# A change to a kernel

A Trainium2 kernel in Tile. Each change is traced through the code before it is run; then its result is given, and at the end why.

## The inputs

From the reference program:

~~~python
D_MODEL = 2048
BATCH = 1
SEQ = 256
DEPTH = 2
DEC_BATCH = 8
DEC_SEQ = 4
PAST_LEN = 2048
PAGE_SIZE = 128
S5_WIDTH = D_MODEL // 2
CONV_WIDTH = D_MODEL - S5_WIDTH
S5_GROUP_CH = 16
S5_GROUPS = S5_WIDTH // S5_GROUP_CH
S5_STATE = 64
IN_COLS = S5_WIDTH + 2 * CONV_WIDTH
CONV_K = 31
D_FF = (11 * D_MODEL) // 4
FFN_K = 3
PE_DIM = 256
LN_EPS = 1e-5
DT_MIN = 1e-3
DT_MAX = 1e-1
ALPHA = (2.0 * DEPTH) ** 0.25
BETA = (8.0 * DEPTH) ** -0.25
kernel_name = "hymba_s5_conformer_convffn_deepnorm_step"
~~~

The reference program's inputs, by name, type and shape:

~~~text
x_prompt: float32 [1, 256, 2048]
x_sample: float32 [8, 4, 2048]
state_s5_re: float32 [2, 8, 64, 64]
state_s5_im: float32 [2, 8, 64, 64]
cache_conv: float32 [2, 8, 30, 1024]
cache_ffn_conv: float32 [2, 8, 2, 11264]
p_prompt: float32 [2, 1, 256, 256]
p_sample: float32 [2, 8, 4, 256]
w_in: float32 [2, 2048, 3072]
s5_lam_re: float32 [2, 64, 64]
s5_lam_im: float32 [2, 64, 64]
s5_log_dt: float32 [2, 64]
s5_b_re: float32 [2, 64, 64, 16]
s5_b_im: float32 [2, 64, 64, 16]
s5_c_re: float32 [2, 64, 16, 64]
s5_c_im: float32 [2, 64, 16, 64]
s5_d: float32 [2, 64, 16]
s5_w_glu: float32 [2, 1024, 1024]
conv_w: float32 [2, 31, 1024]
conv_b: float32 [2, 1024]
conv_ln_g: float32 [2, 1024]
conv_ln_b: float32 [2, 1024]
w_out: float32 [2, 2048, 2048]
ln1_g: float32 [2, 2048]
ln1_b: float32 [2, 2048]
ffn_w_up: float32 [2, 2048, 11264]
ffn_conv_w: float32 [2, 3, 11264]
ffn_conv_b: float32 [2, 11264]
ffn_w_down: float32 [2, 5632, 2048]
ln2_g: float32 [2, 2048]
ln2_b: float32 [2, 2048]
pe_w: float32 [2, 256, 2048]
pe_w_gate: float32 [2, 2048, 2048]
ln3_g: float32 [2, 2048]
ln3_b: float32 [2, 2048]
~~~

## The kernel

This version passes the check below. Parts that the changes do not touch are left out, as marked.

~~~python
from contextlib import ExitStack
import concourse.bass as bass
import concourse.tile as tile
from concourse import mybir
from concourse.masks import make_identity
F32 = mybir.dt.float32
F32R = mybir.dt.float32r
I32 = mybir.dt.int32
AF = mybir.ActivationFunctionType
OP = mybir.AluOpType
P = 128
DM = 2048
KD = DM // P
SEQ = 256
NB = 8
NT = 4
TOK = SEQ + NB * NT
DEPTH = 2
GROUPS = 64
ST = 64
CIN = 16
NPAIR = GROUPS // 2
S5C = 8
CVC = 8
CK = 31
FF = 44
FH = (15, 15, 14)
PEK = 2
EPS = 1e-5
ALPHA = (2.0 * DEPTH) ** 0.25
CW = 30 + SEQ + 1
CS = CK - 1 + NT + 1
CBW = CW + NB * CS
STW = CBW - 3
EW = 2 + SEQ + NB * 6
TG = TOK // 3
UB = 8
SB = 8
SPLIT_AHEAD = 2
RAW_BUFS = 4
SUB_BUFS = 5
LO_BUFS = 4
S5_RATE = 2800.0
LOOK = 1
PRM = {}
# ... lines 46 to 51 left out
NPRM = _o
EPARTS = ((0, 1, 2), (3, 4, 5), (6, 7), (8, 9, 10), (11, 12, 13), (14, 15))
def _order(mat, ms, ks, g):
    ms, ks = list(ms), list(ks)
    out = [(mat, k, m) for k in ks for m in ms[:g]]
    for m in ms[g:]:
        out += [(mat, k, m) for k in ks]
    return out
def layer_phases():
    ph = [("u0", _order("w_in", range(4), range(KD), 4))]
# ... lines 62 to 86 left out
PHASES = layer_phases()
NBLK = sum(len(b) for _, b in PHASES)
NUNIT = NBLK // UB
assert NUNIT * UB == NBLK
class Core:
    def __init__(self, tc, a, ctx):
        self.tc, self.nc, self.a, self.ctx = tc, tc.nc, a, ctx
        self.bg = []
        self.lz, self.lz_n = None, 0
        self.pos = 0
        self.next_dma = 0
        self.next_hi = 0
        self.next_lo = 0
        self.raw = {}
        self.sub = {}
        self.nblk = DEPTH * NBLK
    def stream_dma(self, upto):
        upto = min(upto, self.nblk // UB - 1)
        while self.next_dma <= upto:
            u = self.next_dma
            t = self.wp.tile([P, UB * P], F32, tag="wraw", name="wraw", bufs=RAW_BUFS)
            self.nc.sync.dma_start(t, self.a["wts"][u])
            self.raw[u] = t
            self.next_dma += 1
    def stream_hi(self, upto):
        upto = min(upto, self.nblk // SB - 1)
        while self.next_hi <= upto:
            s = self.next_hi
            self.stream_dma(s + 1)
            hi = self.wp.tile([P, SB * P], F32R, tag="whi", name="whi", bufs=SUB_BUFS)
            self.nc.scalar.activation(hi, self.raw[s], AF.Copy)
            self.sub[s] = [hi]
            self.next_hi += 1
    def stream_lo(self, upto):
        upto = min(upto, self.nblk // SB - 1)
        while self.next_lo <= upto:
            s = self.next_lo
            self.stream_hi(s)
            lo = self.wp.tile([P, SB * P], F32R, tag="wlo", name="wlo", bufs=LO_BUFS)
            self.nc.vector.tensor_tensor(lo, self.raw.pop(s), self.sub[s][0].bitcast(F32), OP.subtract)
            self.sub[s].append(lo)
            self.next_lo += 1
            self.stream_dma(s + RAW_BUFS)
    def next_block(self):
        s, o = divmod(self.pos, SB)
        if o == 0:
            self.stream_hi(s + SPLIT_AHEAD + 1)
            self.stream_lo(s + SPLIT_AHEAD)
            self.sub.pop(s - 1, None)
            self.tick()
        hi, lo = self.sub[s]
        self.pos += 1
        return hi[:, o * P:(o + 1) * P], lo[:, o * P:(o + 1) * P]
    def start(self, gen, rate):
        b = [gen, rate, 0.0]
        self.bg.append(b)
        return b
    def tick(self):
        for b in list(self.bg):
            b[2] = min(b[2] + b[1], 2 * b[1])
            while b[2] > 0 and self.step(b):
                pass
    def step(self, b):
        try:
            cost = next(b[0])
        except StopIteration:
            if b in self.bg:
                self.bg.remove(b)
            return False
        if cost is None:
            return False
        b[2] -= cost
        return True
    def finish(self, b):
        while b in self.bg:
            self.step(b)
    def pipeline(self, n, stages):
        last = max(d for d, _ in stages)
        for t in range(n + last):
            for d, f in stages:
                if 0 <= t - d < n:
                    f(t - d)
            if t >= last:
                yield
    def lazy(self, gen):
        self.lz, self.lz_n = gen, 0
    def need(self, k):
        while self.lz is not None and self.lz_n <= k + LOOK:
            try:
                next(self.lz)
                self.lz_n += 1
            except StopIteration:
                self.lz = None
    def acc_tile(self):
        return self.ps.tile([P, 512], F32, tag="acc", name="acc", bufs=5)
# ... lines 182 to 184 left out
        for _, k, m in blocks:
            tot[m] = tot.get(m, 0) + 1
            seen[m] = 0
        for _, k, m in blocks:
# ... lines 189 to 200 left out
    def ln_begin(self, n):
        return {"n": n, "i": 0}
    def ln_tile(self, tag, bufs=1):
        return self.lp.tile([P, TOK], F32, tag=tag, name=tag, bufs=bufs)
    def ln_banks(self, st, n):
        if st["n"] != DM:
            return [self.acc_tile() for _ in range(n)]
        t = self.ps.tile([P, 2, 512], F32, tag="two", name="lnp", bufs=1)
        return [t[:, i] for i in range(n)]
    def ln_acc(self, st, v):
        nc = self.nc
        i = st["i"]
        if i == 0:
            cps = self.ln_banks(st, 1)[0]
            nc.tensor.matmul(cps[:, :TOK], self.ones_1, v, start=True, stop=True)
            st["c"], st["s1"], st["s2"] = self.ln_tile("ln_c"), self.ln_tile("ln_s1"), self.ln_tile("ln_s2")
            nc.scalar.activation(st["c"], cps[:, :TOK], AF.Copy, scale=1.0 / P)
        nc.vector.tensor_tensor(v, v, st["c"], OP.subtract)
        if i == 0:
            nc.scalar.activation(st["s2"], v, AF.Square)
            st["v0"] = v
        else:
            q = self.ln_tile("ln_q", 2)
            nc.scalar.activation(q, v, AF.Square)
            nc.vector.tensor_tensor(st["s1"], st["v0"] if i == 1 else st["s1"], v, OP.add)
            nc.vector.tensor_tensor(st["s2"], st["s2"], q, OP.add)
        st["i"] += 1
    def ln_finish(self, st, fill=None, keep=False):
# ... lines 229 to 231 left out
        V = nc.vector
# ... lines 233 to 240 left out
        q, h, y, t = [self.lp.tile([TG, 3], F32, tag=f"ln_n{k}", name=f"ln_n{k}", bufs=1) for k in range(4)]
        yi = self.lp.tile([TG, 3], I32, tag="ln_ni", name="ln_ni", bufs=1)
# ... lines 243 to 245 left out
        V.tensor_scalar(h, q, 0.5, None, op0=OP.mult)
        V.tensor_scalar(yi, q.bitcast(I32), 1, None, op0=OP.logical_shift_right)
        V.tensor_scalar(yi, yi, -1.0, 1597463007.0, op0=OP.mult, op1=OP.add)
        V.tensor_copy(y, yi.bitcast(F32))
        for _ in range(4):
# ... lines 251 to 254 left out
        dg = self.lp.tile([TG, 3, TG], F32, tag="ln_dg", name="ln_dg", bufs=1)
# ... lines 256 to 266 left out
    def ln_sub(self, st, v):
        nc = self.nc
        nc.vector.tensor_tensor(v, v, st["md"], OP.subtract)
    def ln_scale(self, st, v):
        t = self.ln_tile("ln_d", 2)
        self.nc.vector.tensor_tensor(t, v, st["r"], OP.mult)
        return t
    def split_hi(self, k, src, scale=1.0):
        self.nc.scalar.activation(self.xh[k], src, AF.Copy, scale=scale)
    def split_lo(self, k, src, scale=1.0):
        if scale == 1.0:
            self.nc.vector.tensor_tensor(self.xl[k], src, self.xh[k].bitcast(F32), OP.subtract)
        else:
            self.nc.vector.scalar_tensor_tensor(self.xl[k], src, scale, self.xh[k].bitcast(F32),
                                                op0=OP.mult, op1=OP.subtract)
    def split_x(self, k, src, scale=1.0):
        self.split_hi(k, src, scale)
        self.split_lo(k, src, scale)
    def xs(self, k):
        self.need(k)
        return self.xh[k], self.xl[k]
    def prm(self, name, i):
        if name in ("ln3_g", "ln3_b"):
            return self.ln3[:, self.layer, int(name == "ln3_b"), i:i + 1]
        o = PRM[name] + i
        return self.par[:, o:o + 1]
    def ln_layer(self, st, which, fill=None):
        nc = self.nc
        self.ln_finish(st, fill)
        gb = [(self.prm(f"ln{which}_g", m), self.prm(f"ln{which}_b", m)) for m in range(KD)]
        def norm(m):
            t = self.ln_scale(st, self.x32[m])
            g, b = gb[m]
            nc.scalar.activation(self.xh[m], t, AF.Identity, bias=b, scale=g)
            nc.scalar.activation(self.x32[m], t, AF.Identity, bias=b, scale=g)
        def low(m):
            nc.vector.tensor_tensor(self.xl[m], self.x32[m], self.xh[m].bitcast(F32), OP.subtract)
        self.lazy(self.pipeline(KD, ((0, lambda m: self.ln_sub(st, self.x32[m])), (1, norm), (3, low))))
    def setup(self, mp):
        nc, a = self.nc, self.a
        C = DEPTH * NPAIR
        V = nc.vector
        slots = []
        def slot():
            n = len(slots)
            t = mp.tile([P, 2 * TOK], F32, tag="sA" if n % 2 else "sB", name="su", bufs=5)
            slots.append(t)
            return t
        cur = [None, 9]
        def tl(w=C):
            k = -(-w // C)
            if cur[1] + k > 9:
                cur[0], cur[1] = slot(), 0
            o = cur[1] * C
            cur[1] += k
            return cur[0][:, o:o + w]
        par = tl(3 * C)
        nc.sync.dma_start(par, a["s5par"])
        lr, li, ld = par[:, 0:C], par[:, C:2 * C], par[:, 2 * C:3 * C]
        dt, x1, th, em1, s1 = tl(), tl(), tl(), tl(), tl()
        MG = 12582912.0
        def exp_parts(x, y, n, r, acc, si):
            V.tensor_scalar(y, x, -87.0, 88.0, op0=OP.max, op1=OP.min)
            V.tensor_scalar(n, y, 1.4426950408889634, MG, op0=OP.mult, op1=OP.add)
            V.tensor_scalar(n, n, -MG, None, op0=OP.add)
            V.scalar_tensor_tensor(r, n, -0.693145751953125, y, op0=OP.mult, op1=OP.add)
            V.scalar_tensor_tensor(r, n, -1.4286068203094172e-06, r, op0=OP.mult, op1=OP.add)
            V.tensor_scalar(acc, r, 1.0 / 40320.0, None, op0=OP.mult)
            for f in (5040.0, 720.0, 120.0, 24.0, 6.0, 2.0, 1.0):
                V.scalar_tensor_tensor(acc, acc, 1.0 / f, r, op0=OP.add, op1=OP.mult)
            V.tensor_scalar(si.bitcast(I32), n, 127.0, 8388608.0, op0=OP.add, op1=OP.mult)
            return acc, si
        w = [tl() for _ in range(5)]
        p, s = exp_parts(ld, *w)
        V.scalar_tensor_tensor(dt, p, 1.0, s, op0=OP.add, op1=OP.mult)
        V.tensor_tensor(x1, lr, dt, OP.mult)
        V.tensor_tensor(th, li, dt, OP.mult)
        yield 2000.0
        C1 = 0.159149169921875
        C2 = 0.15915494309189535 - C1
        thl, t1, t2, f = tl(), tl(), tl(), tl()
        thr = mp.tile([P, C], F32R, tag="yw", name="thr", bufs=1)
        V.tensor_copy(thr, th)
        thh = thr.bitcast(F32)
        V.tensor_tensor(thl, th, thh, OP.subtract)
        V.tensor_scalar(t1, thh, C1, None, op0=OP.mult)
        V.tensor_scalar(t2, t1, MG, -MG, op0=OP.add, op1=OP.add)
        V.tensor_tensor(t1, t1, t2, OP.subtract)
        V.tensor_scalar(t2, thh, C2, None, op0=OP.mult)
        V.scalar_tensor_tensor(t2, thl, 0.15915494309189535, t2, op0=OP.mult, op1=OP.add)
        V.tensor_tensor(f, t1, t2, OP.add)
        V.tensor_scalar(t2, f, MG, -MG, op0=OP.add, op1=OP.add)
        V.tensor_tensor(f, f, t2, OP.subtract)
        V.tensor_scalar(f, f, 0.49999997, -0.5, op0=OP.min, op1=OP.max)
        V.tensor_scalar(t1, f, 4294967296.0, None, op0=OP.mult)
        V.tensor_copy(self.fint, t1)
        yield 1700.0
        p, s = exp_parts(x1, *w)
        V.scalar_tensor_tensor(self.mag, p, 1.0, s, op0=OP.add, op1=OP.mult)
        V.tensor_tensor(em1, p, s, OP.mult)
        V.tensor_scalar(s1, s, -1.0, None, op0=OP.add)
        V.tensor_tensor(em1, em1, s1, OP.add)
        yield 2000.0
        sn, sh, cm, cs = tl(), tl(), tl(), tl()
        nc.scalar.activation(sn, f, AF.Sin, scale=6.283185307179586)
        nc.scalar.activation(sh, f, AF.Sin, scale=3.141592653589793)
        V.scalar_tensor_tensor(cm, sh, -2.0, sh, op0=OP.mult, op1=OP.mult)
        V.tensor_scalar(cs, cm, 1.0, None, op0=OP.add)
        V.tensor_tensor(self.abr, self.mag, cs, OP.mult)
        V.tensor_tensor(self.abi, self.mag, sn, OP.mult)
        nr, den, qr, qi = tl(), tl(), tl(), tl()
        V.tensor_tensor(nr, em1, cs, OP.mult)
        V.tensor_tensor(nr, nr, cm, OP.add)
# ... lines 380 to 387 left out
        V.tensor_tensor(qi, self.abi, lr, OP.mult)
        V.tensor_tensor(t1, nr, li, OP.mult)
        V.tensor_tensor(qi, qi, t1, OP.subtract)
        V.tensor_tensor(qi, qi, den, OP.mult)
        yield 2500.0
        tp = self.ps.tile([P, 512], F32, tag="one", name="tp", bufs=1)
        qt = mp.tile([C, 2, P], F32, tag="y5", name="qt", bufs=1)
        for i, q in enumerate((qr, qi)):
            nc.tensor.transpose(tp[:C, i * P:(i + 1) * P], q, self.ident)
        V.tensor_copy(qt, tp[:C, :2 * P].rearrange("p (i x) -> p i x", i=2))
        for i in range(2):
            nc.sync.dma_start(self.q_d[i], qt[:, i])
        mask2 = tl(2)
        nc.sync.dma_start(mask2, a["mask2"])
        assert len(slots) <= 5
        HC = S5C // 2
        W = HC * ST
        for l in range(DEPTH):
            for z in range(2):
                bt, qb, bb, w1 = slot(), slot(), slot(), slot()
                bt = bt[:, :2 * W].rearrange("p (i x) -> p i x", i=2)
                qb = qb[:, :2 * W].rearrange("p (i c s) -> p i c s", i=2, c=HC)
                bb = bb[:, :2 * W].rearrange("p (i x) -> p i x", i=2)
                w1 = w1[:, :W]
                nc.sync.dma_start(bt, a["s5b"][l][:, :, z * W:(z + 1) * W])
                for i in range(2):
                    src = self.q_d[i].rearrange("(l c x) y -> l c (x y)", l=DEPTH, c=S5C)[l]
                    src = src.rearrange("c (g p) -> g c p", g=8)[:, z * HC:(z + 1) * HC]
                    for g in range(8):
                        nc.sync.dma_start(qb[CIN * g:CIN * g + CIN, i],
                                          src[g:g + 1].to_broadcast([CIN, HC, ST]))
                qf = qb.rearrange("p i c s -> p i (c s)")
                V.tensor_tensor(bb[:, 0], qf[:, 0], bt[:, 0], OP.mult)
                V.tensor_tensor(w1, qf[:, 1], bt[:, 1], OP.mult)
                V.tensor_tensor(bb[:, 0], bb[:, 0], w1, OP.subtract)
                V.tensor_tensor(bb[:, 1], qf[:, 0], bt[:, 1], OP.mult)
                V.tensor_tensor(w1, qf[:, 1], bt[:, 0], OP.mult)
                V.tensor_tensor(bb[:, 1], bb[:, 1], w1, OP.add)
                yield 2000.0
                for gs in range(2):
                    bm = slot()[:, :2 * W].rearrange("p (c i s) -> p c i s", c=HC, i=2)
                    for i in range(2):
                        V.tensor_scalar(bm[:, :, i], bb[:, i].rearrange("p (c s) -> p c s", c=HC),
                                        mask2[:, gs:gs + 1], None, op0=OP.mult)
                    for i in range(2):
                        o = (2 * i + gs) * ST
                        nc.sync.dma_start(self.bm_d[l, z * HC:(z + 1) * HC, :, o:o + ST].rearrange("c p x -> p c x"),
                                          bm[:, :, i])
                yield 800.0
    def tables(self, l):
        nc = self.nc
        for i in range(NPAIR):
            col = l * NPAIR + i
            ph = self.tp.tile([P, TOK], I32, tag="ph", name="ph", bufs=1)
            pc = self.tp.tile([P, TOK], I32, tag="pc", name="pc", bufs=1)
            tb = self.tp.tile([P, 2, TOK], F32, tag="tb", name="tb", bufs=1)
            nc.gpsimd.tensor_tensor(ph, self.tix, self.fint[:, col:col + 1].to_broadcast([P, TOK]), OP.mult)
            nc.gpsimd.tensor_tensor(pc, ph, self.quart.to_broadcast([P, TOK]), OP.add)
            sc = 6.283185307179586 / 4294967296.0
            nc.scalar.activation(tb[:, 1], ph, AF.Sin, scale=sc)
            nc.scalar.activation(tb[:, 0], pc, AF.Sin, scale=sc)
            nc.sync.dma_start(self.tab_d[l, i], tb.rearrange("p a t -> p (a t)"))
            self.tabn[l] = i + 1
            yield 1400.0
    def s5(self, l, mp):
        nc, a = self.nc, self.a
        V, G = nc.vector, nc.gpsimd
        if l == 0:
            yield from self.setup(mp)
        tabs = self.tables(l)
        def tab_upto(i):
            while self.tabn[l] <= min(i, NPAIR - 1):
                next(tabs)
        tab_upto(1)
        fin = mp.tile([P, NPAIR, 2, 9], F32, name="fin", tag="fin")
        h0 = mp.tile([P, NPAIR, 2, NB], F32, name="h0", tag="stb", bufs=2)
        ah = fin[:, :, :, 0:NB]
        hw = mp.tile([P, NPAIR, NB], F32, name="hw", tag="y5")
        nc.sync.dma_start(h0, a["h0"][l])
        sl = slice(l * NPAIR, (l + 1) * NPAIR)
        shp = [P, NPAIR, NB]
        ar = self.abr[:, sl].rearrange("p (c o) -> p c o", o=1).to_broadcast(shp)
        ai = self.abi[:, sl].rearrange("p (c o) -> p c o", o=1).to_broadcast(shp)
        G.tensor_tensor(ah[:, :, 0], h0[:, :, 0], ar, OP.mult)
        G.tensor_tensor(hw, h0[:, :, 1], ai, OP.mult)
        G.tensor_tensor(ah[:, :, 0], ah[:, :, 0], hw, OP.subtract)
        G.tensor_tensor(ah[:, :, 1], h0[:, :, 1], ar, OP.mult)
        G.tensor_tensor(hw, h0[:, :, 0], ai, OP.mult)
        G.tensor_tensor(ah[:, :, 1], ah[:, :, 1], hw, OP.add)
        loads, bus = {}, {}
        def load(i):
            if i >= NPAIR:
                return
            c, q = divmod(i, 4)
            tab_upto(i + 3)
            tb = mp.tile([P, 2, TOK], F32, tag="stb", name="stb", bufs=2)
            nc.sync.dma_start(tb.rearrange("p a t -> p (a t)"), self.tab_d[l, i])
            nc.sync.dma_start(self.bpad[q][32 * q:32 * q + 32], self.bm_d[l, c, 32 * q:32 * q + 32])
            loads[i] = tb
        def decay(i):
            d0 = mp.tile([P, 2 * TOK], F32, tag="sd0", name="sd0", bufs=1)
            col = l * NPAIR + i
            nc.scalar.activation(d0.rearrange("p (r t) -> p r t", r=2),
                                 self.mask01.to_broadcast([P, 2, TOK]), AF.Copy, scale=self.mag[:, col:col + 1])
            return d0
        def inject(i):
            c, q = divmod(i, 4)
            bu = self.ps.tile([P, 2, 512], F32, tag="two", name="bu", bufs=1)
            for r in range(2):
                nc.tensor.matmul(bu[:, r, :TOK], self.bpad[q][:, r * P:(r + 1) * P], self.u32[c],
                                 start=True, stop=True)
            return bu
        def out_mat(c):
            ct = mp.tile([P, 3, P], F32, tag="sct", name="sct", bufs=1)
            nc.sync.dma_start(ct[:, 0:2], a["s5c"][l, c])
            nc.scalar.activation(ct[:, 2], ct[:, 0], AF.Copy, scale=-1.0)
            nc.scalar.activation(ct[:, 1], ct[:, 1], AF.Copy, scale=-1.0)
            return ct
        def project(c, ct, hs):
            y = self.ps.tile([P, 512], F32, tag="one", name="y", bufs=1)
            for j, (w, s, r) in enumerate(((0, 1, 0), (1, 1, 1), (1, 0, 0), (2, 0, 1))):
                for z in range(4):
                    nc.tensor.matmul(y[32 * z:32 * z + 32, :TOK], ct[:, w, 32 * z:32 * z + 32],
                                     hs[z][s][:, r], start=(j == 0), stop=(j == 3),
                                     tile_position=(0, 32 * z))
            return y
        def gelu(c, y):
            u = self.u32[c]
            y5 = mp.tile([P, TOK], F32, tag="y5", name="y5", bufs=1)
            w = mp.tile([P, TOK], F32, tag="yw", name="yw", bufs=1)
            V.scalar_tensor_tensor(y5, u, self.prm("s5_d", c), y[:, :TOK], op0=OP.mult, op1=OP.add)
            nc.scalar.activation(w, y5, AF.Square)
            V.tensor_scalar(w, w, 0.044715, 1.0, op0=OP.mult, op1=OP.add)
            V.tensor_tensor(w, w, y5, OP.mult)
            nc.scalar.activation(w, w, AF.Tanh, scale=0.7978845608028654)
            V.scalar_tensor_tensor(u, w, 1.0, y5, op0=OP.add, op1=OP.mult)
            self.gdone.append(c)
        def last(t):
            return t[:, SEQ - 1:TOK:NT]
        load(0)
        load(1)
        d0 = decay(0)
        while 0 not in self.u_ready:
            yield None
        bu = inject(0)
        yield 100.0
        hs, prev = [], None
        for i in range(NPAIR):
            c, q = divmod(i, 4)
            tb = loads.pop(i)
            if q == 0:
                ct = out_mat(c) if prev is None else None
            shp = [P, 2, TOK]
            cosb = tb[:, 0:1].to_broadcast(shp)
            sinb = tb[:, 1:2].to_broadcast(shp)
            A = mp.tile(shp, F32, tag="sA", name="sA", bufs=5)
            B = mp.tile(shp, F32, tag="sB", name="sB", bufs=5)
            V.tensor_tensor(A, bu[:, :, :TOK], cosb, OP.mult)
            V.tensor_tensor(B, bu[:, :, :TOK], sinb, OP.mult)
            V.tensor_tensor(A[:, 0], A[:, 0], B[:, 1], OP.add)
            V.tensor_tensor(A[:, 1], A[:, 1], B[:, 0], OP.subtract)
            first = A[:, :, SEQ:TOK].rearrange("p r (b t) -> p r b t", t=NT)[:, :, :, 0]
            V.tensor_tensor(first, first, ah[:, i], OP.add)
            if i + 1 < NPAIR:
                while (i + 1) // 4 not in self.u_ready:
                    yield None
                bu = inject(i + 1)
            yield 2200.0
            if prev is not None:
                y = project(*prev)
                ct = out_mat(c)
            Af = A.rearrange("p r t -> p (r t)")
            V.tensor_tensor_scan(Af, d0, Af, 0.0, OP.mult, OP.add)
            if i + 1 < NPAIR:
                d0 = decay(i + 1)
            V.tensor_tensor(B, A, cosb, OP.mult)
            V.tensor_tensor(A, A, sinb, OP.mult)
            load(i + 2)
            G.tensor_tensor(fin[:, i, 0], last(B[:, 0]), last(A[:, 1]), OP.subtract)
            G.tensor_tensor(fin[:, i, 1], last(A[:, 0]), last(B[:, 1]), OP.add)
            hs.append((A, B))
            yield 2050.0
            if prev is not None:
                gelu(prev[0], y)
                prev = None
                yield 1400.0
            if q == 3:
                prev, hs = (c, ct, hs), []
        gelu(prev[0], project(*prev))
        nc.sync.dma_start(a["fin"][l], fin)
    def mixer(self, l, ph):
        nc, a = self.nc, self.a
        V = nc.vector
        with self.tc.tile_pool(name="mx", bufs=1) as mp:
            self.u32 = [mp.tile([P, TOK], F32, name=f"u32_{c}", tag=f"u32_{c}") for c in range(S5C)]
            cvo = [mp.tile([P, TOK], F32, name=f"cvo_{c}", tag=f"cvo_{c}") for c in range(CVC)]
            self.u_ready, self.gdone = set(), []
            scan = self.start(self.s5(l, mp), S5_RATE)
            def ev_u(m, acc):
                nc.scalar.activation(self.u32[m], acc, AF.Copy)
                self.u_ready.add(m)
            self.run(ph["u0"], self.xs, ev_u)
            cst = self.ln_begin(CVC * P)
            stacks, cbuf = {}, {}
            def stack(j):
                cb = cbuf.pop(j)
                out = []
                for b in range(4):
                    t = mp.tile([P, STW], F32, tag="stack", name="stack", bufs=4)
                    for s in range(4):
                        nc.sync.dma_start(t[32 * s:32 * s + 32], cb[32 * b:32 * b + 32, s:s + STW])
                    out.append(t)
                nc.sync.dma_start(a["convo"][l, j], cb)
                cw = mp.tile([P, 4, 8, 32], F32, tag="cw", name="cw", bufs=1)
                nc.sync.dma_start(cw, a["convw"][l, j])
                stacks[j] = (out, cw)
            def window(t, off):
                w = t[:, off:off + (NB - 1) * CS + NT]
                return bass.AP(tensor=w.tensor, offset=w.offset, ap=[list(w.ap[0]), [CS, NB], [1, NT]])
            def conv(j):
                st, cw = stacks.pop(j)
                o = self.ps.tile([P, 512], F32, tag="one", name="cvps", bufs=1)
                for k in range(8):
                    for b in range(4):
                        nc.tensor.matmul(o[32 * b:32 * b + 32, :SEQ], cw[:, b, k], st[b][:, 4 * k:4 * k + SEQ],
                                         start=(k == 0), stop=False, tile_position=(0, 32 * b))
                    for b in range(4):
                        nc.tensor.matmul(o[32 * b:32 * b + 32, SEQ:TOK], cw[:, b, k], window(st[b], CW + 4 * k),
                                         start=False, stop=(k == 7), tile_position=(0, 32 * b))
                nc.scalar.activation(cvo[j], o[:, :TOK], AF.Identity, bias=self.prm("conv_b", j))
                self.ln_acc(cst, cvo[j])
            for j in range(CVC):
                cb = mp.tile([P, CBW], F32, tag="cbuf", name="cbuf", bufs=1)
                nc.sync.dma_start(cb, a["convi"][l, j])
                cbuf[j] = cb
                part = {}
                def ev(m, acc):
                    t = mp.tile([P, TOK], F32, tag="cvt", name="cvt", bufs=3)
                    if m < 16:
                        nc.scalar.activation(t, acc, AF.Copy, scale=0.5)
# ... lines 628 to 630 left out
                    v = part["v"]
                    V.scalar_tensor_tensor(cb[:, 30:30 + SEQ], t[:, :SEQ], 1.0, v[:, :SEQ],
                                           op0=OP.add, op1=OP.mult)
                    new = cb[:, CW:].rearrange("p (b t) -> p b t", t=CS)[:, :, CK - 1:CK - 1 + NT]
                    V.scalar_tensor_tensor(new, t[:, SEQ:].rearrange("p (b t) -> p b t", t=NT), 1.0,
                                           v[:, SEQ:].rearrange("p (b t) -> p b t", t=NT),
                                           op0=OP.add, op1=OP.mult)
                self.run(ph[f"p{j}"], self.xs, ev)
                if j:
                    conv(j - 1)
                stack(j)
                if j == 4:
                    self.run(ph["u1"], self.xs, ev_u)
            self.run(ph["u2"], self.xs, ev_u)
            conv(CVC - 1)
            self.run(ph["u3"], self.xs, ev_u)
            self.ln_finish(cst, keep=True)
            th = {}
            def c_norm(j):
                t = self.ln_scale(cst, cvo[j])
                nc.scalar.activation(cvo[j], t, AF.Identity, bias=self.prm("conv_ln_b", j),
                                     scale=self.prm("conv_ln_g", j))
                nc.scalar.activation(t, cvo[j], AF.Tanh, scale=0.5)
                th[j] = t
            def c_silu(j):
                V.scalar_tensor_tensor(cvo[j], th.pop(j), 1.0, cvo[j], op0=OP.add, op1=OP.mult)
                self.split_hi(j, cvo[j], 0.5)
            self.lazy(self.pipeline(CVC, ((0, lambda j: self.ln_sub(cst, cvo[j])), (1, c_norm), (2, c_silu),
                                          (3, lambda j: self.split_lo(j, cvo[j], 0.5)))))
            def ev_oc(m, acc):
                V.scalar_tensor_tensor(self.x32[m], self.x32[m], ALPHA, acc, op0=OP.mult, op1=OP.add)
                if m >= 4:
                    while self.gdone:
                        c = self.gdone.pop(0)
                        self.split_x(8 + c, self.u32[c])
# ... lines 666 to 670 left out
            def ev_g(m, acc):
                t = mp.tile([P, TOK], F32, tag="cvt", name="gt", bufs=3)
                nc.scalar.activation(t, acc, AF.Tanh, scale=0.25)
                V.scalar_tensor_tensor(t, t, 1.0, self.u32[m], op0=OP.add, op1=OP.mult)
                self.split_x(m, t, 0.25)
# ... lines 676 to 678 left out
            def ev_os(m, acc):
                V.tensor_tensor(self.x32[m], self.x32[m], acc, OP.add)
                self.ln_acc(st, self.x32[m])
            self.run(ph["os"], self.xs, ev_os)
        return st
    def load_p(self, l):
        nc = self.nc
        p32 = self.tp.tile([P, PEK, TOK], F32, name="p32", tag="tb", bufs=1)
        nc.sync.dma_start(p32, self.a["pt"][l])
        nc.scalar.activation(self.phi, p32, AF.Copy)
        nc.vector.tensor_tensor(self.plo, p32, self.phi.bitcast(F32), OP.subtract)
    def embed_part(self, ph, z, e):
        self.run(ph[f"e{z}"], lambda k: (self.phi[:, k], self.plo[:, k]),
                 lambda m, acc: self.nc.scalar.activation(e[m % 8], acc, AF.Copy, scale=0.5))
    def ffn(self, l, ph, st, e8):
        nc, a = self.nc, self.a
        V = nc.vector
        with self.tc.tile_pool(name="ff", bufs=1) as fp:
            NH = 2 * max(FH)
            ring = [fp.tile([P, EW], F32, name=f"fe{i}", tag=f"fe{i}") for i in range(3)]
# ... lines 699 to 701 left out
            hh = [fp.tile([P, TOK], F32R, name=f"hh{i}", tag=f"hh{i}") for i in range(nh)]
            hl = [fp.tile([P, TOK], F32R, name=f"hl{i}", tag=f"hl{i}") for i in range(nh)]
            tabs = self.start(self.tables(l + 1), 300.0) if l + 1 < DEPTH else None
            cnt = [0]
            half = {}
            def samp(t, o, n):
                return t[:, o:o + NB * 6].rearrange("p (b x) -> p b x", x=6)[:, :, :n]
            def ev_up(m, acc):
                e = ring[cnt[0] % 3]
                cnt[0] += 1
                j = m % FF
                z = 2 * (j - j0) + m // FF
                es = e[:, 2 + SEQ:].rearrange("p (b x) -> p b x", x=6)
                nc.gpsimd.tensor_copy(es[:, :, 0:2], cache[:, z])
                nc.scalar.activation(e[:, 2:2 + SEQ], acc[:, :SEQ], AF.Copy)
                nc.scalar.activation(es[:, :, 2:6], acc[:, SEQ:].rearrange("p (b t) -> p b t", t=NT), AF.Copy)
                o = fp.tile([P, EW], F32, tag="fo", name="fo", bufs=3)
                w = EW - 2
# ... lines 720 to 723 left out
                V.scalar_tensor_tensor(o[:, :w], e[:, 0:EW - 2], self.prm("ffn_conv_w0", m), o[:, :w],
                                       op0=OP.mult, op1=OP.add)
                nc.gpsimd.tensor_copy(stage[:, z, :, 0], e[:, SEQ:EW:6])
                nc.gpsimd.tensor_copy(stage[:, z, :, 1], e[:, SEQ + 1:EW:6])
                if m < FF:
                    half[j] = o
                    return
                g = half.pop(j)
                th = fp.tile([P, EW], F32, tag="fth", name="fth", bufs=3)
                nc.scalar.activation(th[:, :w], g[:, :w], AF.Tanh, scale=0.5)
                V.scalar_tensor_tensor(g[:, :w], th[:, :w], 1.0, g[:, :w], op0=OP.add, op1=OP.mult)
                h = th[:, :TOK]
                V.tensor_tensor(h[:, :SEQ], g[:, :SEQ], o[:, :SEQ], OP.mult)
                V.tensor_tensor(h[:, SEQ:].rearrange("p (b t) -> p b t", t=NT),
                                self.samp4(g), self.samp4(o), OP.mult)
                i = j - j0
                nc.scalar.activation(hh[i], h, AF.Copy, scale=0.5)
                V.scalar_tensor_tensor(hl[i], h, 0.5, hh[i].bitcast(F32), op0=OP.mult, op1=OP.subtract)
            self.ln_layer(st, 1, lambda z: self.embed_part(ph, z, e8))
            st = self.ln_begin(DM)
            def ev_d0(m, acc):
                V.scalar_tensor_tensor(self.x32[m], self.x32[m], ALPHA, acc, op0=OP.mult, op1=OP.add)
            def ev_dn(m, acc):
                V.tensor_tensor(self.x32[m], self.x32[m], acc, OP.add)
                if last:
                    self.ln_acc(st, self.x32[m])
            j0 = 0
            for h, n in enumerate(FH):
                last = h == len(FH) - 1
                cache = fp.tile([P, NH, NB, 2], F32, name="fcache", tag="fcache")
                nc.sync.dma_start(cache[:, :2 * n], a["ffni"][l][:, j0:j0 + n].rearrange("p j g b t -> p (j g) b t"))
                stage = fp.tile([P, NH, 9, 2], F32, name="fstage", tag="fstage")
                self.run(ph[f"up{h}"], self.xs, ev_up)
                nc.sync.dma_start(a["ffno"][l][:, j0:j0 + n].rearrange("p j g b t -> p (j g) b t"), stage[:, :2 * n])
                self.run(ph[f"dn{h}"], lambda k: (hh[k - j0], hl[k - j0]), ev_d0 if h == 0 else ev_dn)
                j0 += n
# ... lines 760 to 762 left out
    def samp4(self, t):
        w = t[:, SEQ + 2:SEQ + 2 + (NB - 1) * 6 + NT]
        return bass.AP(tensor=w.tensor, offset=w.offset, ap=[list(w.ap[0]), [6, NB], [1, NT]])
    def embed(self, l, ph, st, e8):
        nc, a = self.nc, self.a
        V = nc.vector
        with self.tc.tile_pool(name="pg", bufs=1) as ep:
            e = e8 + [ep.tile([P, TOK], F32, name=f"e{m}", tag=f"e{m}") for m in range(8, KD)]
            self.ln_layer(st, 2, lambda z: self.embed_part(ph, 3 + z, e[8:]))
            st3 = self.ln_begin(DM)
            def ev(m, acc):
                t = ep.tile([P, TOK], F32, tag="et", name="et", bufs=2)
                nc.scalar.activation(t, acc, AF.Tanh, scale=0.5)
                V.scalar_tensor_tensor(t, t, 1.0, e[m], op0=OP.add, op1=OP.mult)
                V.scalar_tensor_tensor(self.x32[m], self.x32[m], ALPHA, t, op0=OP.mult, op1=OP.add)
                self.ln_acc(st3, self.x32[m])
# ... lines 779 to 783 left out
        def out(m):
            t = self.ln_scale(st3, self.x32[m])
            nc.scalar.activation(self.x32[m], t, AF.Identity, bias=self.prm("ln3_b", m), scale=self.prm("ln3_g", m))
            nc.sync.dma_start(a["y"][m], self.x32[m])
        for _ in self.pipeline(KD, ((0, lambda m: self.ln_sub(st3, self.x32[m])), (1, out))):
            pass
    def build(self):
        nc, tc, a = self.nc, self.tc, self.a
        ctx = self.ctx
        self.pp = ctx.enter_context(tc.tile_pool(name="pp", bufs=1))
        self.wp = ctx.enter_context(tc.tile_pool(name="wp", bufs=1))
        self.lp = ctx.enter_context(tc.tile_pool(name="lp", bufs=1))
        self.tp = ctx.enter_context(tc.tile_pool(name="tp", bufs=1))
        self.ps = ctx.enter_context(tc.tile_pool(name="ps", bufs=1, space=bass.MemoryType.PSUM))
        self.dp = ctx.enter_context(tc.tile_pool(name="dp", bufs=1, space=bass.MemoryType.DRAM))
        pp = self.pp
        self.x32 = [pp.tile([P, TOK], F32, name=f"x32_{k}") for k in range(KD)]
        self.xh = [pp.tile([P, TOK], F32R, name=f"xh_{k}") for k in range(KD)]
        self.xl = [pp.tile([P, TOK], F32R, name=f"xl_{k}") for k in range(KD)]
        self.ones_v = pp.tile([P, P], F32, name="ones_v")
        self.ones_d = pp.tile([P, P], F32, name="ones_d")
        self.ones_1 = pp.tile([P, P], F32, name="ones_1")
        self.ident = pp.tile([P, P], F32, name="ident")
        self.quart = pp.tile([P, 1], I32, name="quart")
        self.tix = pp.tile([P, TOK], I32, name="tix")
        self.mask01 = pp.tile([P, 1, TOK], F32, name="mask01")
        self.bpad = [pp.tile([P, 256], F32, name=f"bpad{q}") for q in range(4)]
        for k in range(0, 4):
            nc.sync.dma_start(self.x32[k], a["xt"][k])
        self.stream_dma(0)
        for k in range(4, KD):
            nc.sync.dma_start(self.x32[k], a["xt"][k])
        nc.vector.memset(self.ones_v, 1.0 / (CVC * P))
        nc.vector.memset(self.ones_d, 1.0 / DM)
        nc.vector.memset(self.ones_1, 1.0)
        make_identity(nc, self.ident)
        nc.gpsimd.memset(self.quart, 1 << 30)
        nc.gpsimd.iota(self.tix[:, :SEQ], pattern=[[1, SEQ]], base=0, channel_multiplier=0)
        nc.gpsimd.iota(self.tix[:, SEQ:], pattern=[[0, NB], [1, NT]], base=0, channel_multiplier=0)
        nc.gpsimd.memset(self.mask01, 1.0)
        nc.gpsimd.memset(self.mask01[:, 0, 0:1], 0.0)
        nc.gpsimd.memset(self.mask01[:, 0, SEQ:TOK:NT], 0.0)
        for q in range(4):
            nc.gpsimd.memset(self.bpad[q], 0.0)
        self.lazy(self.pipeline(KD, ((0, lambda k: self.split_hi(k, self.x32[k])),
                                     (1, lambda k: self.split_lo(k, self.x32[k])))))
        self.ln3 = pp.tile([P, DEPTH, 2, KD], F32, name="ln3")
        nc.sync.dma_start(self.ln3, a["ln3"])
        self.tabn = [0] * DEPTH
        C = DEPTH * NPAIR
        self.mag = pp.tile([P, C], F32, name="mag")
        self.abr = pp.tile([P, C], F32, name="abr")
        self.abi = pp.tile([P, C], F32, name="abi")
        self.fint = pp.tile([P, C], I32, name="fint")
        self.phi = pp.tile([P, PEK, TOK], F32R, name="phi")
        self.plo = pp.tile([P, PEK, TOK], F32R, name="plo")
        self.bm_d = self.dp.tile([DEPTH, S5C, P, 256], F32, name="bm_d")
        self.tab_d = self.dp.tile([DEPTH, NPAIR, P, 2 * TOK], F32, name="tab_d")
        self.q_d = self.dp.tile([2, C, P], F32, name="q_d")
        ph = dict(PHASES)
        for l in range(DEPTH):
            self.layer = l
            self.par = pp.tile([P, NPRM], F32, name="par", tag="par", bufs=1)
            nc.sync.dma_start(self.par, a["prm"][l])
            st = self.mixer(l, ph)
            with tc.tile_pool(name="e8", bufs=1) as ep:
                e8 = [ep.tile([P, TOK], F32, name=f"e{m}", tag=f"e{m}") for m in range(8)]
# ... lines 851 to 853 left out
def hybrid_kernel(tc, a):
    with tc.manual_schedule(), ExitStack() as ctx:
        Core(tc, a, ctx).build()
def _pack(inp):
    import numpy as np
    f = {k: np.asarray(v, dtype=np.float32) for k, v in inp.items()}
    o = {}
    wts = np.empty((DEPTH, NUNIT, P, UB, P), np.float32)
    seq = [b for _, bl in PHASES for b in bl]
    for mat in sorted({b[0] for b in seq}):
        idx = np.array([i for i, b in enumerate(seq) if b[0] == mat])
        ks = np.array([seq[i][1] for i in idx])
        ms = np.array([seq[i][2] for i in idx])
        for l in range(DEPTH):
            w = f[mat][l]
# ... lines 869 to 871 left out
    def feat(xp, xs):
        x = np.concatenate([xp.reshape(SEQ, -1), xs.reshape(NB * NT, -1)], 0)
        return np.ascontiguousarray(x.T)
    o["xt"] = feat(f["x_prompt"], f["x_sample"]).reshape(KD, P, TOK)
    o["pt"] = np.stack([feat(f["p_prompt"][l], f["p_sample"][l]).reshape(PEK, P, TOK).transpose(1, 0, 2)
                        for l in range(DEPTH)])
    prm = np.zeros((DEPTH, P, NPRM), np.float32)
    for l in range(DEPTH):
        def put(name, v):
            v = v.reshape(-1, P).T
            prm[l, :, PRM[name]:PRM[name] + v.shape[1]] = v
        for n in ("ln1_g", "ln1_b", "ln2_g", "ln2_b", "conv_b", "conv_ln_g", "conv_ln_b",
                  "ffn_conv_b", "s5_d"):
            put(n, f[n][l])
        for t in range(3):
            put(f"ffn_conv_w{t}", f["ffn_conv_w"][l, t])
    o["prm"] = prm
    o["ln3"] = np.stack([f[n].reshape(DEPTH, KD, P) for n in ("ln3_g", "ln3_b")], 1).transpose(3, 0, 1, 2)
    def st(v):
        return v.reshape(DEPTH, NPAIR, 2, ST).transpose(2, 3, 0, 1).reshape(P, DEPTH * NPAIR)
    ld = np.broadcast_to(f["s5_log_dt"][..., None], (DEPTH, GROUPS, ST))
    o["s5par"] = np.stack([st(f["s5_lam_re"]), st(f["s5_lam_im"]), st(ld)], 1)
    o["s5b"] = np.stack([f[n].reshape(DEPTH, S5C, 8, ST, CIN).transpose(0, 2, 4, 1, 3).reshape(DEPTH, P, S5C * ST)
                         for n in ("s5_b_re", "s5_b_im")], 2)
    c = np.zeros((DEPTH, S5C, 2, ST, 2, 4, 2, CIN), np.float32)
    for i, n in enumerate(("s5_c_re", "s5_c_im")):
        v = f[n].reshape(DEPTH, S5C, 4, 2, CIN, ST)
        for gs in range(2):
            c[:, :, gs, :, i, :, gs, :] = v[:, :, :, gs].transpose(0, 1, 4, 2, 3)
    o["s5c"] = c.reshape(DEPTH, S5C, P, 2, P)
    o["h0"] = np.stack([f[n].reshape(DEPTH, NB, NPAIR, 2, ST).transpose(0, 3, 4, 2, 1).reshape(DEPTH, P, NPAIR, NB)
                        for n in ("state_s5_re", "state_s5_im")], 3)
    cw = np.zeros((DEPTH, CVC, 4, 32, 4, 8, 32), np.float32)
    w = np.zeros((DEPTH, 32, CVC * P), np.float32)
    w[:, :CK] = f["conv_w"]
    w = w.reshape(DEPTH, 8, 4, CVC, 4, 32).transpose(0, 3, 2, 5, 4, 1)
    for i in range(32):
        cw[:, :, :, i, :, :, i] = w[:, :, :, i]
    o["convw"] = cw.reshape(DEPTH, CVC, P, 4, 8, 32)
    cv = np.zeros((DEPTH, CVC, P, CBW), np.float32)
    cc = f["cache_conv"].reshape(DEPTH, NB, CK - 1, CVC, P).transpose(0, 3, 4, 1, 2)
    for b in range(NB):
        cv[..., CW + b * CS:CW + b * CS + CK - 1] = cc[:, :, :, b]
    o["convi"] = cv
    o["ffni"] = f["cache_ffn_conv"].reshape(DEPTH, NB, 2, 2, FF, P).transpose(0, 5, 4, 3, 1, 2)
    m2 = np.zeros((P, 2), np.float32)
    for g in range(8):
        m2[g * CIN:(g + 1) * CIN, g % 2] = 1.0
    o["mask2"] = m2
    return {k: np.ascontiguousarray(v) for k, v in o.items()}
OUTS = {
    "y": (KD, P, TOK),
    "fin": (DEPTH, P, NPAIR, 2, 9),
    "convo": (DEPTH, CVC, P, CBW),
    "ffno": (DEPTH, P, FF, 2, 9, 2),
}
def _unpack(r):
    import numpy as np
    y = r["y"].reshape(DM, TOK)
    yp = np.ascontiguousarray(y[:, :SEQ].T).reshape(1, SEQ, DM)
    ys = np.ascontiguousarray(y[:, SEQ:].T).reshape(NB, NT, DM)
    fin = r["fin"].reshape(DEPTH, 2, ST, NPAIR, 2, 9).transpose(4, 0, 5, 3, 1, 2)
    fin = np.ascontiguousarray(fin).reshape(2, DEPTH, 9, GROUPS, ST)
    co = r["convo"]
    cp = np.ascontiguousarray(co[..., SEQ:SEQ + CK - 1].transpose(0, 3, 1, 2)).reshape(DEPTH, 1, CK - 1, CVC * P)
    cs = co[..., CW:].reshape(DEPTH, CVC, P, NB, CS)[..., NT:NT + CK - 1]
    cs = np.ascontiguousarray(cs.transpose(0, 3, 4, 1, 2)).reshape(DEPTH, NB, CK - 1, CVC * P)
    ff = np.ascontiguousarray(r["ffno"].transpose(0, 4, 5, 3, 2, 1)).reshape(DEPTH, 9, 2, 2 * FF * P)
    return (yp, ys, fin[0][:, :1], fin[1][:, :1], cp, ff[:, :1],
            fin[0][:, 1:], fin[1][:, 1:], cs, ff[:, 1:])
def kernel(**inputs):
# ... lines 943 to 947 left out
    for name, v in packed.items():
        arrays[f"in_{name}_dram"] = v
        a[name] = nc.dram_tensor(f"in_{name}_dram", v.shape, F32, kind="ExternalInput").ap()
    for i, (name, shape) in enumerate(OUTS.items()):
        a[name] = nc.dram_tensor(f"out_{i}_dram", shape, F32, kind="ExternalOutput").ap()
# ... lines 953 to 957 left out
~~~

## The check

Each version is built for the chip and then run in the instruction-level simulator with its race detector on. The run must end, and the outputs must be finite and agree with the reference within bounds. A version can fail by a data race, a semaphore race, a deadlock, NaN or inf, wrong values, a read of memory that it has not written, or a refusal by the build. The simulator fills memory that was never written with NaN and refuses most reads of bytes that still belong to an earlier tile. Tile gives a tile its slot at its first write; tiles of one tag take their slots in the order in which the code first writes them, while other ready work may be reordered; a deadlock over slots is found when the kernel is built.

## Change 1, to the kernel above

~~~diff
--- before.py
+++ after.py
@@ -397,43 +397,36 @@
         V.tensor_copy(qt, tp[:C, :2 * P].rearrange("p (i x) -> p i x", i=2))
         for i in range(2):
             nc.sync.dma_start(self.q_d[i], qt[:, i])
-        mask2 = tl(2)
-        nc.sync.dma_start(mask2, a["mask2"])
         assert len(slots) <= 5
-        HC = S5C // 2
-        W = HC * ST
+        W = S5C * ST
+        qg = mp.tile([8, 2, DEPTH, S5C, ST], F32, tag="stack", name="qg", bufs=1)
+        for i in range(2):
+            src = self.q_d[i].rearrange("(x y) z -> x (y z)", y=4)
+            nc.sync.dma_start(qg[:, i].rearrange("g l c p -> g (l c) p"), src.rearrange("x (g p) -> g x p", g=8))
         for l in range(DEPTH):
-            for z in range(2):
-                bt, qb, bb, w1 = slot(), slot(), slot(), slot()
-                bt = bt[:, :2 * W].rearrange("p (i x) -> p i x", i=2)
-                qb = qb[:, :2 * W].rearrange("p (i c s) -> p i c s", i=2, c=HC)
-                bb = bb[:, :2 * W].rearrange("p (i x) -> p i x", i=2)
-                w1 = w1[:, :W]
-                nc.sync.dma_start(bt, a["s5b"][l][:, :, z * W:(z + 1) * W])
-                for i in range(2):
-                    src = self.q_d[i].rearrange("(l c x) y -> l c (x y)", l=DEPTH, c=S5C)[l]
-                    src = src.rearrange("c (g p) -> g c p", g=8)[:, z * HC:(z + 1) * HC]
-                    for g in range(8):
-                        nc.sync.dma_start(qb[CIN * g:CIN * g + CIN, i],
-                                          src[g:g + 1].to_broadcast([CIN, HC, ST]))
-                qf = qb.rearrange("p i c s -> p i (c s)")
-                V.tensor_tensor(bb[:, 0], qf[:, 0], bt[:, 0], OP.mult)
-                V.tensor_tensor(w1, qf[:, 1], bt[:, 1], OP.mult)
-                V.tensor_tensor(bb[:, 0], bb[:, 0], w1, OP.subtract)
-                V.tensor_tensor(bb[:, 1], qf[:, 0], bt[:, 1], OP.mult)
-                V.tensor_tensor(w1, qf[:, 1], bt[:, 0], OP.mult)
-                V.tensor_tensor(bb[:, 1], bb[:, 1], w1, OP.add)
-                yield 2000.0
+            bt = [slot()[:, :W] for _ in range(2)]
+            qb = [self.acc_tile() for _ in range(2)]
+            for i in range(2):
+                nc.sync.dma_start(bt[i], a["s5b"][l, i])
+                nc.tensor.matmul(qb[i], self.repl, qg[:, i, l].rearrange("g c p -> g (c p)"), start=True, stop=True)
+            bb = [slot()[:, :W] for _ in range(2)]
+            w1 = slot()[:, :W]
+            V.tensor_tensor(bb[0], qb[0], bt[0], OP.mult)
+            V.tensor_tensor(w1, qb[1], bt[1], OP.mult)
+            V.tensor_tensor(bb[0], bb[0], w1, OP.subtract)
+            yield 1800.0
+            V.tensor_tensor(bb[1], qb[0], bt[1], OP.mult)
+            V.tensor_tensor(w1, qb[1], bt[0], OP.mult)
+            V.tensor_tensor(bb[1], bb[1], w1, OP.add)
+            yield 1800.0
+            for i in range(2):
                 for gs in range(2):
-                    bm = slot()[:, :2 * W].rearrange("p (c i s) -> p c i s", c=HC, i=2)
-                    for i in range(2):
-                        V.tensor_scalar(bm[:, :, i], bb[:, i].rearrange("p (c s) -> p c s", c=HC),
-                                        mask2[:, gs:gs + 1], None, op0=OP.mult)
-                    for i in range(2):
-                        o = (2 * i + gs) * ST
-                        nc.sync.dma_start(self.bm_d[l, z * HC:(z + 1) * HC, :, o:o + ST].rearrange("c p x -> p c x"),
-                                          bm[:, :, i])
-                yield 800.0
+                    bm = slot()[:, :W]
+                    V.tensor_scalar(bm, bb[i], self.mask2[:, gs:gs + 1], None, op0=OP.mult)
+                    o = (2 * i + gs) * ST
+                    nc.sync.dma_start(self.bm_d[l, :, :, o:o + ST].rearrange("c p x -> p c x"),
+                                      bm.rearrange("p (c s) -> p c s", c=S5C))
+            yield 1400.0
     def tables(self, l):
         nc = self.nc
         for i in range(NPAIR):
@@ -500,9 +493,10 @@
         def out_mat(c):
             ct = mp.tile([P, 3, P], F32, tag="sct", name="sct", bufs=1)
             nc.sync.dma_start(ct[:, 0:2], a["s5c"][l, c])
+            return ct
+        def out_neg(ct):
             nc.scalar.activation(ct[:, 2], ct[:, 0], AF.Copy, scale=-1.0)
             nc.scalar.activation(ct[:, 1], ct[:, 1], AF.Copy, scale=-1.0)
-            return ct
         def project(c, ct, hs):
             y = self.ps.tile([P, 512], F32, tag="one", name="y", bufs=1)
             for j, (w, s, r) in enumerate(((0, 1, 0), (1, 1, 1), (1, 0, 0), (2, 0, 1))):
@@ -572,6 +566,7 @@
                 prev = None
                 yield 1400.0
             if q == 3:
+                out_neg(ct)
                 prev, hs = (c, ct, hs), []
         gelu(prev[0], project(*prev))
         nc.sync.dma_start(a["fin"][l], fin)
@@ -591,28 +586,27 @@
             stacks, cbuf = {}, {}
             def stack(j):
                 cb = cbuf.pop(j)
-                out = []
-                for b in range(4):
-                    t = mp.tile([P, STW], F32, tag="stack", name="stack", bufs=4)
-                    for s in range(4):
-                        nc.sync.dma_start(t[32 * s:32 * s + 32], cb[32 * b:32 * b + 32, s:s + STW])
-                    out.append(t)
+                d = self.dp.tile([P, CBW], F32, tag="cb_d", name="cb_d", bufs=2)
+                nc.sync.dma_start(d, cb)
+                out = mp.tile([P, 4, STW], F32, tag="stack", name="stack", bufs=1)
+                for s in range(4):
+                    nc.sync.dma_start(out[32 * s:32 * s + 32], d[:, s:s + STW].rearrange("(b c) w -> c b w", b=4))
                 nc.sync.dma_start(a["convo"][l, j], cb)
                 cw = mp.tile([P, 4, 8, 32], F32, tag="cw", name="cw", bufs=1)
                 nc.sync.dma_start(cw, a["convw"][l, j])
                 stacks[j] = (out, cw)
-            def window(t, off):
-                w = t[:, off:off + (NB - 1) * CS + NT]
+            def window(t, b, off):
+                w = t[:, b, off:off + (NB - 1) * CS + NT]
                 return bass.AP(tensor=w.tensor, offset=w.offset, ap=[list(w.ap[0]), [CS, NB], [1, NT]])
             def conv(j):
                 st, cw = stacks.pop(j)
                 o = self.ps.tile([P, 512], F32, tag="one", name="cvps", bufs=1)
                 for k in range(8):
                     for b in range(4):
-                        nc.tensor.matmul(o[32 * b:32 * b + 32, :SEQ], cw[:, b, k], st[b][:, 4 * k:4 * k + SEQ],
+                        nc.tensor.matmul(o[32 * b:32 * b + 32, :SEQ], cw[:, b, k], st[:, b, 4 * k:4 * k + SEQ],
                                          start=(k == 0), stop=False, tile_position=(0, 32 * b))
                     for b in range(4):
-                        nc.tensor.matmul(o[32 * b:32 * b + 32, SEQ:TOK], cw[:, b, k], window(st[b], CW + 4 * k),
+                        nc.tensor.matmul(o[32 * b:32 * b + 32, SEQ:TOK], cw[:, b, k], window(st, b, CW + 4 * k),
                                          start=False, stop=(k == 7), tile_position=(0, 32 * b))
                 nc.scalar.activation(cvo[j], o[:, :TOK], AF.Identity, bias=self.prm("conv_b", j))
                 self.ln_acc(cst, cvo[j])
@@ -829,6 +823,10 @@
                                      (1, lambda k: self.split_lo(k, self.x32[k])))))
         self.ln3 = pp.tile([P, DEPTH, 2, KD], F32, name="ln3")
         nc.sync.dma_start(self.ln3, a["ln3"])
+        self.mask2 = pp.tile([P, 2], F32, name="mask2")
+        self.repl = pp.tile([8, P], F32, name="repl")
+        nc.sync.dma_start(self.mask2, a["mask2"])
+        nc.sync.dma_start(self.repl, a["repl"])
         self.tabn = [0] * DEPTH
         C = DEPTH * NPAIR
         self.mag = pp.tile([P, C], F32, name="mag")
@@ -892,7 +890,7 @@
     ld = np.broadcast_to(f["s5_log_dt"][..., None], (DEPTH, GROUPS, ST))
     o["s5par"] = np.stack([st(f["s5_lam_re"]), st(f["s5_lam_im"]), st(ld)], 1)
     o["s5b"] = np.stack([f[n].reshape(DEPTH, S5C, 8, ST, CIN).transpose(0, 2, 4, 1, 3).reshape(DEPTH, P, S5C * ST)
-                         for n in ("s5_b_re", "s5_b_im")], 2)
+                         for n in ("s5_b_re", "s5_b_im")], 1)
     c = np.zeros((DEPTH, S5C, 2, ST, 2, 4, 2, CIN), np.float32)
     for i, n in enumerate(("s5_c_re", "s5_c_im")):
         v = f[n].reshape(DEPTH, S5C, 4, 2, CIN, ST)
@@ -918,6 +916,10 @@
     for g in range(8):
         m2[g * CIN:(g + 1) * CIN, g % 2] = 1.0
     o["mask2"] = m2
+    rp = np.zeros((8, P), np.float32)
+    for g in range(8):
+        rp[g, g * CIN:(g + 1) * CIN] = 1.0
+    o["repl"] = rp
     return {k: np.ascontiguousarray(v) for k, v in o.items()}
 OUTS = {
     "y": (KD, P, TOK),
~~~

### Trace

1. The hunks in order.
   - setup: `mask2` leaves the slots. New `qg` is [8,2,2,8,64], mp tag "stack". `bt`, `bb`, `w1`, `bm` come from `slot()`. `qb` is two PSUM tiles from `acc_tile()` (tag "acc"), filled by `matmul(qb[i], self.repl, qg...)`. Yields are 1800, 1800, 1400 per layer.
   - s5: negation moves from `out_mat` to `out_neg`, called at q == 3.
   - mixer: `stack(j)` goes through DRAM tile `cb_d` (bufs 2) into one [P,4,STW] tile, tag "stack", bufs 1. `window` and `conv` index `[:, b, ...]`.
   - build: `mask2` [P,2] and `repl` [8,P] are loaded into pp.
   - _pack: the s5b stack axis goes from 2 to 1; `repl` is added.

2. Shapes in setup. W = 8*64 = 512, so a `qb` tile is [P,512] fp32, 2048 bytes, exactly one bank. `slot()` gives 576 columns, so 512 fit. `s5b` is now [2,2,128,512] and `a["s5b"][l, i]` is [128,512]. `q_d[i]` is [64,128] with row l*32 + c*4 + q. Grouping by y=4 gives x = l*8 + c (16 rows) of 512, split into g=8 by 64. Position q*128+z equals g*64+p, the order that the old code used. `repl[g, 16g..16g+15] = 1` copies row g to 16 partitions. The contraction is over 8 partitions starting at 0, with both operands fp32 in SBUF. Legal.

3. Do `repl` and `mask2` have a writer before their reads? Both DMAs are in the printed part of build, before the mixer call. Their space is about half a KiB, while "stack" stays at 4*564*4 = 9024 bytes (formerly four tiles of 2256). `qg` needs 2*2*8*64*4 = 8192, within that slot.

4. `out_neg`: is each `ct` negated once before `project`? At i=0 `ct = out_mat(0)`. At i=3 `out_neg(ct)` runs, then prev is set. At i=4 `project(*prev)` is followed by `ct = out_mat(1)`, negated at i=7. The last is negated at i=31, ahead of the closing `project`. Order of the two negations is kept. Closed.

5. `stack`: `d[:, s:s+STW]` viewed as "(b c) w -> c b w" gives partition c and block b, row 32b+c, as `cb[32*b:32*b+32]` did. s+STW is at most 3+564 = 567 = CBW. The rearrangement is on the DRAM side. `conv(j-1)` precedes `stack(j)`, so the single slot is freed by matmuls already issued. Closed.

6. Can `qg` and the first `stack` tile, sharing one slot, cross? The phase lists are partly left out, but u0 is printed: 4*16 = 64 blocks, 8 ticks. S5_RATE is 2800. Ticks, using the printed yields:
   - tick 1: 2800, pay 2000, pay 1700, balance -900
   - tick 2: 1900, pay 2000, balance -100
   - tick 3: 2700, pay 2500, leaves 200; the next step runs the `qg` DMA and the l=0 matmuls, pays 1800, balance -1600
   - tick 4: 1200, pay 1800, balance -600
   - tick 5: 2200, pay 1400, leaves 800; the l=1 matmuls are emitted, balance -1000

   The last `qg` read is emitted at tick 5, still inside u0, and `stack(0)` comes after p0. That sharing is harmless.

7. The same timetable raises another question: how many "acc" slots are taken at tick 3? `acc_tile` has `bufs=5`. PSUM is otherwise filled by "two" (2 banks) and "one" (1 bank): 5+2+1 = 8. u0 is `_order("w_in", range(4), range(KD), 4)`, whose first line gives for each k the blocks m=0..3. All four sums are therefore open from k=0 until k=15. Tick 3 falls at pos 16, that is k=4. Part of `run` is left out, but `tot`/`seen` count per m, and an output spanning all k must stay in its accumulator until `ev_u(m, acc)`. Four slots are held.

8. The l=0 step then writes `qb[0]` into slot 5 and `qb[1]` into a sixth tile of the tag. Which slot can be released?
   - Each u0 slot is freed only after its k=15 matmul and `ev_u`. The order under `tc.manual_schedule()` puts the k=4..15 matmuls behind the `qb[1]` matmul on TensorE, and the skill page on TensorE states that matmuls start and complete in program order.
   - `qb[0]` is freed after `V.tensor_tensor(bb[1], qb[0], bt[1], ...)`, which stands behind `V.tensor_tensor(w1, qb[1], bt[1], ...)` on VectorE. That one needs the unwritten `qb[1]`.

   Both ways out go through the matmul that is waiting. The cycle is closed.

9. Could unseen lines shift this out of u0? Lines 380-387 of setup lie before the 2500 yield. A hidden cost there would have to exceed about 14000 for `qb` to slip past 8 ticks. The old form of the step needed no "acc" tile: it fetched `qb` by DMA into SBUF, and the background's transpose uses "one". The one spare acc bank was enough before; conv's `ln_banks` takes one tile, after u0.

10. Weighing: layouts, negation, the stack route and slot sharing close. The PSUM demand is six live tiles on five slots, with the sixth write preceding every release. It does not depend on timing, only on emission order. The forecast is a slot deadlock, found when the kernel is built.

Verdict before the run: it deadlocks (chance of passing: 5 in 100).

### Result

The version deadlocked.

~~~text
DeadlockException: Deadlock detected!
Tile ph_590 (needed by I-593, InstTensorTensor from kernel.py::437) is waiting for a slot of tag 'ph' (without tag= or offset=, a tile's tag is its name) of pool 'tp' (bufs=1); all of that tag's slots are held by ph_582.
Tile whi_467 (needed by I-468, InstActivation from kernel.py::117) is waiting for a slot of tag 'whi' (without tag= or offset=, a tile's tag is its name) of pool 'wp' (bufs=5); all of that tag's slots are held by whi_214, whi_218, whi_299, whi_351, whi_430.
Tile wraw_434 (needed by I-435, InstDMACopy from kernel.py::108) is waiting for a slot of tag 'wraw' (without tag= or offset=, a tile's tag is its name) of pool 'wp' (bufs=4); all of that tag's slots are held by wraw_224, wraw_228, wraw_303, wraw_355.
Tile acc_391 (needed by I-395, InstMatmult from kernel.py::411) is waiting for a slot of tag 'acc' (without tag= or offset=, a tile's tag is its name) of pool 'ps' (bufs=5); all of that tag's slots are held by acc_264, acc_273, acc_277, acc_281, acc_390.
If the tiles on a line above must be live at the same time, raise bufs= for their tag or give some of them another tag.
  line 955, in kernel: with tile.TileContext(nc) as tc:
~~~

## Trying a fix

Steps 7 and 8 found this fault. In the last line of the message, acc_391 is `qb[1]`, needed by matmul I-395, acc_390 is `qb[0]`, and acc_264, acc_273, acc_277 and acc_281 are the four open u0 sums. Setup needs two banks outside "acc"; the idle tag "two" has them.

~~~diff
--- before.py
+++ after.py
@@ -406,5 +406,6 @@
         for l in range(DEPTH):
             bt = [slot()[:, :W] for _ in range(2)]
-            qb = [self.acc_tile() for _ in range(2)]
+            qp = self.ps.tile([P, 2, 512], F32, tag="two", name="qp", bufs=1)
+            qb = [qp[:, i] for i in range(2)]
             for i in range(2):
                 nc.sync.dma_start(bt[i], a["s5b"][l, i])
~~~

Each `qb` now fills one bank of the "two" tile, and PSUM stays at eight banks. The layer 0 reads are emitted before layer 1 writes, and `inject(0)` comes after setup. The costs dropped from 11200 to 10000, but the wait for u0 caps the balance at 5600 either way, so later interleaving likely stays put. The remaining risk is a fault hidden by the deadlock: the new DMA views or the DRAM route in `stack`. Chance of passing: 84 in 100.

The patched version passed the check.

The run confirms that moving `qb` to tag "two" clears the deadlock; it was a simulator run, not one on a chip. The patch cures the fault for the check and keeps the change. Layer 1's matmuls wait for layer 0's reads of the single buffer. Naming the four u0 sums rests on the left-out `run`. `project` and `gelu` hold "one" across a yield, so `conv` stays safe there by pacing alone, as it did before the change.

## Why change 1 failed

The deciding rule is the slot count in the code together with the order that `tc.manual_schedule()` fixes on each engine's queue: under it, a write that waits for a slot must not stand ahead of all the work that can release one. Before the change, setup took no "acc" tile. It fetched `qb` by DMA into SBUF, so the phase's four sums and one spare slot sufficed. In tag "two", each reuse waits only for reads emitted earlier.

On a chip. The build stops while the instructions are being ordered, so no program exists and nothing reaches a chip.

The trace in hindsight. Steps 7 and 8 decided it, and the message bears out their slot count. Step 6's timetable, tick 3 at pos 16, also fits: the two `qb` tiles are numbered between whi_351 and whi_430, likely the hi tiles made at pos 16 and pos 24. Step 7 leaned on the partly left-out `run`, and step 9 on unseen setup lines; the result fits both readings. The patched version, otherwise the same, bears out in the simulator the closed points on layout, negation and the "stack" slot.

To carry over. When background work interleaved with an open accumulation phase starts taking tiles from the same PSUM tag, count the sums held open at the emission point plus the new tiles against `bufs`. Then, under `tc.manual_schedule()`, check whether any release can come without standing behind the waiting matmul on its in-order queue and without needing, directly or through another engine's queue, the output of that matmul.
